# A change to a kernel

A Trainium2 kernel in raw Bass. Each change is traced through the code before it is run; then its result is given, and at the end why.

## The inputs

From the reference program:

~~~python
D_MODEL = 2048
BATCH = 1
SEQ = 256
DEPTH = 1
N_MIXERS = 3
D_FF = 4 * D_MODEL
D_PLE = 256
NORM_EPS = 1e-6
LN_EPS = 1e-5
NEG = -1e30
NSA_HEADS = 16
NSA_KV_HEADS = 4
NSA_HPG = NSA_HEADS // NSA_KV_HEADS
NSA_HEAD_DIM = D_MODEL // NSA_HEADS
NSA_CMP_LEN = 32
NSA_CMP_STRIDE = 16
NSA_CMP_HIDDEN = NSA_HEAD_DIM
NSA_SEL_LEN = 64
NSA_SEL_TOPK = 16
NSA_SEL_LOCAL = 2
NSA_WINDOW = 512
NSA_Q_BLOCK = 32
NSA_FORCE = 1e9
NSA_IN_WIDTH = NSA_HEADS * NSA_HEAD_DIM + 6 * NSA_KV_HEADS * NSA_HEAD_DIM + 3 * NSA_HEADS
CONV_WIDTH = 31
CONV_INNER = D_MODEL
GLA_HEADS = 4
GLA_DK = D_MODEL // 2 // GLA_HEADS
GLA_DV = D_MODEL // GLA_HEADS
GLA_GATE_RANK = 16
GLA_GATE_NORM = 16.0
GLA_CHUNK = 64
GLA_IN_WIDTH = 2 * GLA_HEADS * GLA_DK + 2 * GLA_HEADS * GLA_DV + GLA_GATE_RANK
MIX_WIDTH = D_MODEL
BLOCK = 128
EPS = 1e-6
SWA_HEADS = 16
SWA_KV_HEADS = 2
SWA_HEAD_DIM = 64
SWA_GROUP = SWA_HEADS // SWA_KV_HEADS
WINDOW = 128
REL_BUCKETS = 32
REL_MAX_DIST = 128
MLA_HEADS = 8
def setup_inputs(seed=0):
    out = dict(first_inputs(seed))
    for name, value in second_inputs(seed + 1).items():
        if name != "x":
            out[name + "_2"] = value
    return out
def setup_inputs(seed=0):
    import zlib
    import numpy as np
    out = dict(_drawn_inputs(seed))
    spreads = {}
    factors = {'norm_mix': 8.0,
     'norm_ffn': 3.435,
     'norm_ple': 200.0,
     'norm_final': 2.675,
     'nsa_cmp_pos_k': 8.0,
     'nsa_cmp_pos_v': 8.0,
     'b_mod_2': 3.643,
     'attn_norm_g_2': 8.0,
     'swa_sinks_2': 26.67,
     'rel_bias_2': 3.228,
     'mla_q_norm_g_2': 8.0,
     'mla_kv_norm_g_2': 8.0,
     'mlp_norm_g_2': 6.149,
     'final_norm_g_2': 21.9}
    for name, (base, spread) in spreads.items():
        noise = np.random.default_rng([zlib.crc32(name.encode()), seed]).standard_normal(out[name].shape)
        drawn = base * np.exp(spread * noise) if base else spread * noise
        out[name] = __import__('jax').numpy.asarray(drawn.astype(out[name].dtype))
    for name, factor in factors.items():
        out[name] = (out[name] * factor).astype(out[name].dtype)
    return out
~~~

## The kernel

This version passes the check below. Parts that the changes do not touch are left out, as marked.

~~~python
from contextlib import ExitStack, contextmanager
import concourse.bass as bass
from concourse import mybir
import numpy as np
F32 = mybir.dt.float32
F32R = mybir.dt.float32r
BF16 = mybir.dt.bfloat16
ALU = mybir.AluOpType
ACT = mybir.ActivationFunctionType
AX = mybir.AxisListType
P = 128
S = 256
D = 2048
T = S // P
KC = D // P
BANKS = KC // 2
NW = 512
NG = D // NW
# ... lines 19 to 28 left out
MLA_HEADS, Q_RANK, KV_RANK, NOPE, ROPE, VD = 8, 384, 128, 128, 64, 128
QK = NOPE + ROPE
GT = 3 * P
SLOTS = 4
# ... lines 33 to 40 left out
    def at(self, sem, ahead=0):
        v = self.n.get(sem, 0) + ahead
        return self.reg * self.per[sem] + v if self.reg is not None and self.per.get(sem) else v
    def next(self, sem, k=1):
        self.n[sem] = self.n.get(sem, 0) + k
        return self.at(sem)
@contextmanager
def loop(engine, counts, trips, per):
    before = dict(counts.n)
# ... lines 50 to 57 left out
def program(nc, a):
    with ExitStack() as ctx:
# ... lines 60 to 76 left out
        xs = place("xs", [P, KC, 2, S], F32R)
        h = place("h", [P, T, D])
        work = area(8192)
        half = place("half", [P, 4, S], at=work)
# ... lines 81 to 89 left out
        U = area(43008)
# ... lines 91 to 106 left out
        xn = place("xn", [P, T, D], at=U)
# ... lines 108 to 130 left out
        ident = place("ident", [P, P])
# ... lines 132 to 137 left out
        modcol = place("modcol", [P, 6, KC])
# ... lines 139 to 143 left out
        sumsq = place("sumsq", [P, T, 4])
        norm = place("norm", [P, 3, 4])
        affine = place("affine", [P, KC])
        angle = place("angle", [P, 2, T, ROPE // 2])
        sinks = place("sinks", [P, SWA_HEADS])
        eps = place("eps", [P, 2])
        sumsq2 = place("sumsq2", [P, T, 4])
        rinv = place("rinv", [P, 2 * T])
        COL = dict(mix=0, ffn=16, ple=32, attn=48, mlp=64, q=80, kv=83, b=P, k=P + 96, v=2 * P, c=2 * P + CMP_LEN)
# ... lines 153 to 156 left out
        ps = ctx.enter_context(nc.psum_tensor("ps", [P, 8, 512], F32))
# ... lines 158 to 160 left out
        def sem(name):
            return ctx.enter_context(nc.semaphore(name))
        landed = [sem(f"landed{i}") for i in range(SLOTS)]
        upper_ready, lower_ready, step_used = sem("upper_ready"), sem("lower_ready"), sem("step_used")
        direct_used = sem("direct_used")
        half_copied, evacuated = sem("half_copied"), sem("evacuated")
# ... lines 167 to 173 left out
        rows_turned, cols_ready, c_sigmoid, c_ready = sem("rows_turned"), sem("cols_ready"), sem("c_sigmoid"), sem("c_ready")
        bias_placed, bias_sum, bias_table, bias_stored = sem("bias_placed"), sem("bias_sum"), sem("bias_table"), sem("bias_stored")
        h_ready, squares, squares_v, mean_ready = sem("h_ready"), sem("squares"), sem("squares_v"), sem("mean_ready")
# ... lines 177 to 182 stand in the diff
        scaled_a, scaled_v, turned, x_upper, x_ready = sem("scaled_a"), sem("scaled_v"), sem("turned"), sem("x_upper"), sem("x_ready")
        mod_cols = sem("mod_cols")
        gain_landed, p_landed, p_turned, p_upper, p_ready = sem("gain_landed"), sem("p_landed"), sem("p_turned"), sem("p_upper"), sem("p_ready")
# ... lines 186 to 205 left out
        act_step, dve_step, pool_step = sem("act_step"), sem("dve_step"), sem("pool_step")
# ... lines 207 to 220 left out
        PIECES = [(0, 2 * NW), (2 * NW, NW), (3 * NW, NW)]
# ... lines 222 to 224 left out
        def std_steps(n):
            return [(0, 2, 0, n), (2, 2, 0, n)]
# ... lines 227 to 364 left out
            def link(op):
                op.then_inc(pool_step, 1)
                pool.wait_ge(pool_step, c.next(pool_step))
# ... lines 368 to 425 left out
        def _(act):
            c = Counts()
            st = dict(unit=0, step=0)
            def link(op):
                op.then_inc(act_step, 1)
                act.wait_ge(act_step, c.next(act_step))
            def split(K, N, spec, first):
                k0, nk, n0, nn = spec
                if first and st["unit"] == 0:
                    act.wait_ge(w_first, 16)
                    st["unit"] += 1
                elif first or st["step"] == 1:
                    slot = (st["unit"] - (not first)) % SLOTS
                    act.wait_ge(landed[slot], c.next(landed[slot], 16))
                    st["unit"] += first
                slot = (st["unit"] - 1) % SLOTS
                if st["step"] >= SLOTS:
                    act.wait_ge(step_used, c.at("steps", 1 - SLOTS))
                src = slot_view(raw, slot, K, N)[:, k0:k0 + nk, n0:n0 + nn]
                dst = slot_view(upper, st["step"] % SLOTS, nk, nn)
                nc.scalar.activation(dst, src, ACT.Copy).then_inc(upper_ready, 1)
                st["step"] += 1
                c.next("steps")
            def split_ahead(steps=SLOTS):
                for s in range(steps):
                    split(4, NW, std_steps(NW)[s % 2], s % 2 == 0)
# ... lines 452 to 456 left out
            def group_summed(ahead):
                act.wait_ge(step_used, c.at("steps", -ahead))
            def none(ahead):
                c.next("groups")
# ... lines 461 to 478 left out
            def square(t, i, o, n, sem_, sums=sumsq):
                out = summed[:].rearrange("p a s -> p (a s)")[:, 0:n]
                nc.scalar.activation(out, h[:, t, o:o + n], ACT.Square,
                                     accum_out=sums[:, t, i:i + 1]).then_inc(sem_, 1)
                act.wait_ge(sem_, c.next(sem_))
            def squares_ahead(load_roots=True):
                if load_roots:
                    link(nc.scalar.activation(norm[:, 1, 2:3], eps[:, 0:1], ACT.Sqrt))
                if st_groups():
                    act.wait_ge(evacuated, c.at("groups"))
                for i, (o, n) in enumerate(PIECES[:-1]):
                    square(0, i, o, n, act_step)
            def root():
                act.wait_ge(mean_ready, c.next(mean_ready))
                nc.scalar.activation(norm[:, 1, 0:2], norm[:, 0, 0:2], ACT.Sqrt, bias=eps[:, 0:1],
                                     scale=1.0 / D).then_inc(rms_ready, 1)
            def root_mean(first):
                first()
                square(0, len(PIECES) - 1, *PIECES[-1], squares)
                root()
                c.next(rstd_ready)
            def root_of(t):
                act.wait_ge(mean_ready, c.next(mean_ready))
                nc.scalar.activation(norm[:, 1, t:t + 1], norm[:, 0, t:t + 1], ACT.Sqrt, bias=eps[:, 0:1],
                                     scale=1.0 / D).then_inc(rms_ready, 1)
                c.next(rstd_ready)
            def square_sum(g):
                def f(ahead):
                    act.wait_ge(evacuated, c.at("groups"))
# ... lines 508 to 514 left out
            def roots_of_both():
                act.wait_ge(mean_ready, c.next(mean_ready))
                nc.scalar.activation(norm[:, 1, 0:2], norm[:, 0, 0:2], ACT.Sqrt, bias=eps[:, 1:2], scale=1.0 / D)
                nc.scalar.activation(norm[:, 1, 2:4], norm[:, 0, 2:4], ACT.Sqrt, bias=eps[:, 0:1],
                                     scale=1.0 / D).then_inc(rms_ready, 1)
                c.next(rstd_ready)
            def rescale(norms):
                for t in range(T):
                    if t:
# ... lines 524 to 544 stand in the diff
                    for k in (2 * b, 2 * b + 1):
                        src = ps[:, b0 + b % 4, S * (k % 2):S * (k % 2) + S]
                        if shift is None:
                            op = nc.scalar.activation(xs[:, k, 0, :], src, ACT.Copy, scale=gain[:, k:k + 1])
                        else:
# ... lines 550 to 555 stand in the diff
                        behind[b]()
            def st_groups():
                return c.n.get("groups", 0)
            def all_evacuated():
                act.wait_ge(evacuated, c.at("groups"))
# ... lines 561 to 567 left out
            def tile_squares(t, half_):
                def f():
# ... lines 570 to 575 left out
                    nc.scalar.activation(summed[:].rearrange("p a s -> p (a s)"), h[:, t, o:o + 2 * NW], ACT.Square,
                                         accum_out=sumsq[:, t, half_:half_ + 1]).then_inc(in_squares, 1)
# ... lines 578 to 583 left out
            to_features(vcol[:, COL["mix"]:COL["mix"] + KC], ahead=0,
                        behind={1: c_sigmoids, 3: tile_squares(0, 0), 4: tile_squares(1, 0), 5: tile_squares(0, 1), 6: last_squares_in})
# ... lines 586 to 688 left out
            def pin_upper(ahead):
                act.wait_ge(p_turned, 1)
                nc.scalar.activation(pin[:, :, 0, :], ps[:, 2, :].rearrange("p (k s) -> p k s", s=S),
                                     ACT.Copy).then_inc(p_upper, 1)
# ... lines 693 to 695 left out
            def upper_pair(b, bank):
                act.wait_ge(turned, c.next(turned))
                for k in (2 * b, 2 * b + 1):
                    op = nc.scalar.activation(xs[:, k, 0, :], ps[:, bank, S * (k % 2):S * (k % 2) + S], ACT.Copy,
                                              scale=vcol[:, COL["ffn"] + k:COL["ffn"] + k + 1])
                op.then_inc(x_upper, 1)
            def tile_squares(t, half_):
                o = half_ * 2 * NW
                nc.scalar.activation(summed[:].rearrange("p a s -> p (a s)"), h[:, t, o:o + 2 * NW], ACT.Square,
                                     accum_out=sumsq[:, t, half_:half_ + 1]).then_inc(row_squares, 1)
                act.wait_ge(row_squares, c.next(row_squares))
            def raw_features():
# ... lines 708 to 714 left out
                for s in range(8):
                    split(4, NW, std_steps(NW)[s % 2], s % 2 == 0)
                    if s in (0, 1, 6, 7):
                        b = s + 4 if s < 2 else s
                        upper_pair(b, bank + b % 2)
                    if s == 2:
                        none(0)
# ... lines 722 to 732 stand in the diff
                    if g or not start:
                        group(pending)
                    pending = [copy_half((p0 + g) % 2), upper_hidden(g)]
                for g in range(NG):
                    group(pending)
                    pending = [none]
            def ffn():
                p0 = st_groups() % 2
# ... lines 741 to 751 left out
            def first_embed():
                group_summed(NG - 1)
                nc.scalar.activation(embed[:, :, 0:NW], ps[:, e0:e0 + 2, :], ACT.Copy).then_inc(embed_out, 1)
# ... lines 755 to 759 left out
            def gate_of(g):
                def f(ahead):
                    group_summed(ahead)
                    act.wait_ge(evacuated, c.at("groups"))
# ... lines 764 to 777 left out
            def last_squares():
                junk = summed[:].rearrange("p a s -> p (a s)")
# ... lines 780 to 796 left out
            p0 = st_groups() % 2
# ... lines 798 to 801 left out
            def latent_roots(ahead):
                act.wait_ge(lat_squares, 1)
                nc.scalar.activation(norm[:, 1, 0:2], norm[:, 0, 0:2], ACT.Sqrt, bias=eps[:, 0:1], scale=1.0 / Q_RANK)
                nc.scalar.activation(norm[:, 1, 2:4], norm[:, 0, 2:4], ACT.Sqrt, bias=eps[:, 0:1],
                                     scale=1.0 / KV_RANK).then_inc(lat_rms, 1)
            def latent_upper(ahead):
                for k in range(4):
                    act.wait_ge(lat_turned, k // 2 + 1)
                    dst = cqs[:, k, 0, :] if k < 3 else ckvs[:, 0, 0, :]
                    op = nc.scalar.activation(dst, ps[:, 2 + k // 2, S * (k % 2):S * (k % 2) + S], ACT.Copy,
                                              scale=vcol[:, COL["q"] + k:COL["q"] + k + 1])
# ... lines 813 to 833 left out
            for s in range(2):
# ... lines 835 to 838 left out
                act.wait_ge(evacuated, c.at("groups"))
                if s == 0:
                    nc.scalar.activation(half[:], ps[:, 0:4, S:2 * S], ACT.Copy).then_inc(half_copied, 1)
                else:
                    nc.scalar.activation(half[:, 0, :], ps[:, 0, S:2 * S], ACT.Copy).then_inc(half_copied, 1)
                    nc.scalar.activation(half[:, 1:4, :], ps[:, 1:4, S:2 * S], ACT.Copy).then_inc(half_copied, 1)
                none(0)
                if s == 0:
                    for v in (1, 0):
# ... lines 848 to 851 left out
                        nc.scalar.activation(vb[:, :, 4 * v:4 * v + 4, :],
                                             ps[:, 4 + 2 * v:6 + 2 * v, :].rearrange("p t (h d) -> p t h d", d=VD),
                                             ACT.Copy).then_inc(v_stored, 1)
            heads_out(3, qn[:, 0:4, :].rearrange("p h s -> p (h s)"), 6, 2)
            heads_out(4, qn[:, 4:8, :].rearrange("p h s -> p (h s)"), 4, 2)
            attention(LATE_JOBS, len(NSA_JOBS), SCALE.get,
                      lambda: heads_out(5, qr[:].rearrange("p h s -> p (h s)"), 6, 2), ahead_of_last=2)
# ... lines 859 to 866 stand in the diff
            for i, (o, n) in enumerate(PIECES[:-1]):
                square(0, i, o, n, early_squares)
            none(0)
            act.wait_ge(tile_added, 1)
            square(0, len(PIECES) - 1, *PIECES[-1], squares)
            for t in range(T):
                root_of(t)
                act.wait_ge(rstd_ready, c.at(rstd_ready))
                act.wait_ge(pregained, t + 1)
                for i in range(2):
                    v = h[:, t, i * NW:(i + 1) * NW]
                    nc.scalar.activation(v, v, ACT.Copy, scale=norm[:, 2, t:t + 1]).then_inc(out_a, 1)
        @block.vector
        def _(dve):
            c = Counts()
            st = dict(unit=0, step=0, mod=0)
            def link(op):
                op.then_inc(dve_step, 1)
                dve.wait_ge(dve_step, c.next(dve_step))
            def split(K, N, spec, first):
                k0, nk, n0, nn = spec
                st["unit"] += first
                slot = (st["unit"] - 1) % SLOTS
                dve.wait_ge(upper_ready, c.next(upper_ready))
                src = slot_view(raw, slot, K, N)[:, k0:k0 + nk, n0:n0 + nn]
                up, low = (slot_view(x, st["step"] % SLOTS, nk, nn) for x in (upper, lower))
                nc.vector.tensor_tensor(low, src, up, ALU.subtract).then_inc(lower_ready, 1)
                st["step"] += 1
                c.next("steps")
# ... lines 896 to 920 left out
            def split_ahead(first, last):
                for s in range(first, last):
                    split(4, NW, std_steps(NW)[s % 2], s % 2 == 0)
# ... lines 924 to 932 left out
            def group_summed(ahead):
                dve.wait_ge(step_used, c.at("steps", -ahead))
            def done(op):
                op.then_inc(evacuated, 1)
                c.next("groups")
            def own_before():
                if c.n.get("groups", 0):
                    dve.wait_ge(evacuated, c.at("groups"))
# ... lines 941 to 945 left out
            def square(parity):
                def f(ahead):
                    dve.wait_ge(half_copied, c.next(half_copied))
                    done(nc.vector.tensor_tensor(summed[:], ps[:, 4 * parity:4 * parity + 4, 0:S], half[:], ALU.add))
                    own_before()
                    nc.vector.scalar_tensor_tensor(summed[:], summed[:], 0.0, summed[:], ALU.max,
                                                   ALU.mult).then_inc(squared, 1)
                return f
# ... lines 954 to 961 left out
            def add_rows(parity, g, gain=None, row_scale=None):
                def f(ahead):
                    group_summed(ahead)
                    hv = h[:, :, g * NW:(g + 1) * NW]
                    own_before()
                    if row_scale is not None:
                        for t in range(T):
                            op = nc.vector.scalar_tensor_tensor(hv[:, t], ps[:, 4 * parity + t, :], row_scale[:, t:t + 1], hv[:, t],
                                                                ALU.mult, ALU.add)
                        done(op)
                        return
                    if gain is None:
                        done(nc.vector.tensor_tensor(hv, rows_of(parity), hv, ALU.add))
                        return
                    gv = gain[:, g * NW:(g + 1) * NW].unsqueeze(1).to_broadcast([P, T, NW])
                    sv = half[:].rearrange("p (t a) s -> p t (a s)", t=T)
                    link(nc.vector.tensor_tensor(sv, rows_of(parity), gv, ALU.mult))
                    done(nc.vector.tensor_tensor(hv, sv, hv, ALU.add))
                return f
# ... lines 981 to 985 left out
            def square_piece(i, junk, sem_):
                o, n = PIECES[i]
                v = h[:, 1, o:o + n]
                nc.vector.tensor_tensor_reduce(junk[:, 0:n], v, v, 1.0, 0.0, ALU.mult, ALU.add,
                                               sumsq[:, 1, i:i + 1]).then_inc(sem_, 1)
                dve.wait_ge(sem_, c.next(sem_))
            half_flat = half[:].rearrange("p a s -> p (a s)")
            def squares_ahead(junk=half_flat):
                own_before()
                for i in range(len(PIECES) - 1):
                    square_piece(i, junk, squares_v)
            def mean(pieces):
                dve.wait_ge(squares, c.next(squares))
                nc.vector.tensor_reduce(norm[:, 0, 0:2], sumsq[:, :, 0:pieces], AX.X, ALU.add).then_inc(mean_ready, 1)
                dve.wait_ge(rms_ready, c.next(rms_ready))
                nc.vector.reciprocal(norm[:, 2, 0:2], norm[:, 1, 0:2]).then_inc(rstd_ready, 1)
                dve.wait_ge(rstd_ready, c.next(rstd_ready))
            def root_mean(first, junk=half_flat):
                first()
                square_piece(len(PIECES) - 1, junk, squares_v)
                mean(len(PIECES))
            def scale_tile(shift=None, gain=None):
                for q in range(4):
                    nc.vector.tensor_scalar(xn[:, 1, q * NW:(q + 1) * NW], h[:, 1, q * NW:(q + 1) * NW],
                                            norm[:, 2, 1:2], None, ALU.mult).then_inc(scaled_v, 1)
                if shift is not None:
                    nc.vector.scalar_tensor_tensor(affine[:], shift[1], 1.0, gain, ALU.add, ALU.mult).then_inc(mod_cols, 1)
                    dve.wait_ge(mod_cols, c.next(mod_cols))
# ... lines 1014 to 1020 stand in the diff
                            op = nc.vector.scalar_tensor_tensor(xs[:, k, 1, :], src, gain[:, k:k + 1], xs[:, k, 0, :],
                                                                ALU.mult, ALU.subtract)
                        else:
                            op = nc.vector.tensor_scalar(tmp[:, k % 2, :], src, affine[:, k:k + 1],
# ... lines 1025 to 1030 stand in the diff
                    if shift is not None:
                        dve.wait_ge(x_ready, c.at(x_ready, b + 1))
                    if b >= ahead:
                        split(4, NW, std_steps(NW)[b % 2], b % 2 == 0)
                    if behind and b in behind:
                        behind[b]()
                    if mods is not None and b in mods:
                        add_mod(mods[b])
                c.next(x_ready, BANKS)
            def mean_of(t):
                nc.vector.tensor_reduce(norm[:, 0, t:t + 1], sumsq[:, t, 0:len(PIECES)], AX.X, ALU.add).then_inc(mean_ready, 1)
                dve.wait_ge(rms_ready, c.next(rms_ready))
                nc.vector.reciprocal(norm[:, 2, t:t + 1], norm[:, 1, t:t + 1]).then_inc(rstd_ready, 1)
                dve.wait_ge(rstd_ready, c.next(rstd_ready))
            def final_norm(gain, bank):
                dve.wait_ge(gain_landed, 32)
                dve.wait_ge(early_squares, 2)
                o, n = PIECES[-1]
                for t in range(T):
                    nc.vector.tensor_tensor(h[:, t, 0:o], h[:, t, 0:o], gainlast[:, 0:o], ALU.mult).then_inc(pregained, 1)
# ... lines 1051 to 1057 stand in the diff
                    link(nc.vector.tensor_tensor(sv, ps[:, bank + t, :], gain[:, o:o + n], ALU.mult))
                    nc.vector.tensor_tensor(hv, sv, hv, ALU.add).then_inc(tile_added, 1)
                    if t == 0:
                        dve.wait_ge(squares, c.next(squares))
                    else:
                        dve.wait_ge(tile_added, 2)
                        square_piece(len(PIECES) - 1, half_flat, squares_v)
                    mean_of(t)
                    o1 = HALVES[0][1]
                    nc.vector.tensor_scalar(h[:, t, o1:o], h[:, t, o1:o], norm[:, 2, t:t + 1], None, ALU.mult).then_inc(out_v, 1)
# ... lines 1068 to 1080 left out
            def input_factor(ahead):
                dve.wait_ge(in_squares, 2 * T)
                nc.vector.tensor_reduce(norm[:, 0, 0:2], sumsq[:, :, 0:2], AX.X, ALU.add).then_inc(mean_ready, 1)
                dve.wait_ge(rms_ready, c.next(rms_ready))
# ... lines 1085 to 1230 left out
            def maxima(job, m, t):
                kind, i, b = job
                par, sb = m % 2, banks_of(kind)[0]
# ... lines 1234 to 1252 left out
            def attention(jobs, base, after_bias={}):
                for n in range(len(jobs)):
                    kind, i, b = jobs[n]
                    m, par = base + n, (base + n) % 2
# ... lines 1257 to 1275 left out
            def late_attention(jobs, base):
                for n in range(len(jobs)):
                    m, par = base + n, (base + n) % 2
# ... lines 1279 to 1282 left out
                    for t in range(T):
# ... lines 1284 to 1289 left out
                        if t == 0 and 2 <= n < 2 + SLOTS:
                            split(4, NW, std_steps(NW)[n % 2], n % 2 == 0)
                    op.then_inc(prob_ready, 1)
                for n in range(len(jobs) - 3, len(jobs)):
                    if n == len(jobs) - 1:
                        for step_ in range(2):
                            split(4, NW, std_steps(NW)[step_ % 2], step_ % 2 == 0)
# ... lines 1297 to 1308 stand in the diff
                    g = vcol[:, COL["ffn"] + k:COL["ffn"] + k + 1]
                    op = nc.vector.scalar_tensor_tensor(xs[:, k, 1, :], ps[:, bank, S * (k % 2):S * (k % 2) + S], g, xs[:, k, 0, :],
                                                        ALU.mult, ALU.subtract)
                op.then_inc(x_ready, 1)
                c.next(x_ready)
            def raw_features(p0, mods):
                bank = 4 * ((p0 + NG - 1) % 2) + 2
# ... lines 1316 to 1332 left out
            def row_scale_squared():
# ... lines 1334 to 1336 left out
                nc.vector.reciprocal(rinv[:, 0:T], rinv[:, T:2 * T]).then_inc(row_scales, 1)
                dve.wait_ge(row_scales, 1)
            def project(gain=None, mods=None, first=(), raw=False, first_step=SLOTS, **norm_args):
                p0 = st_par()
                for g in range(NG - 1 if raw else NG):
                    group([add_rows((p0 + g - 1) % 2, g - 1, gain)] if g else first,
                          mods=None if mods is None else mods + 2 * g, at=(3, 6) if g else (6, 7),
                          start=0 if g else first_step)
                if raw:
# ... lines 1346 to 1352 stand in the diff
                                        ALU.subtract).then_inc(p_ready, 1)
            project(mods=0, first=[nothing, nothing, pin_lower], raw=True)
            def quarter(pending, p0, gain, m, first_split=False):
                for g in range(NG):
                    if g or not first_split:
                        group(pending, mods=None if m is None else 8 + 2 * g)
                    pending = [square((p0 + g) % 2), lower_hidden(g)]
                for g in range(NG):
                    group(pending, mods=None if m is None else 2 * g, store=m if g == 0 else None)
                    pending = [add_rows((p0 + g) % 2, g, gain, rinv if m is not None else None)]
            def ffn(gain, modulated):
                p0 = st_par()
# ... lines 1365 to 1395 left out
            def gated(g):
                def f(ahead):
                    sv, hv = half[:].rearrange("p (t a) s -> p t (a s)", t=T), h[:, :, g * NW:(g + 1) * NW]
# ... lines 1399 to 1407 left out
            def regained(g):
                def f(ahead):
# ... lines 1410 to 1413 left out
                    hv = h[:, :, g * NW:(g + 1) * NW]
# ... lines 1415 to 1489 left out
            def latent_lower(ahead):
                for k in range(4):
                    dve.wait_ge(lat_upper, k // 2 + 1)
                    up, low = (cqs[:, k, j, :] if k < 3 else ckvs[:, 0, j, :] for j in range(2))
# ... lines 1494 to 1546 left out
            nc.vector.tensor_tensor(kn[:, 4, :], ps[:, 0, 0:S], half[:, 0, :], ALU.add).then_inc(kn_first, 1)
            dve.wait_ge(half_copied, c.next(half_copied))
            done(nc.vector.tensor_tensor(kn[:, 5:8, :], ps[:, 1:4, 0:S], half[:, 1:4, :], ALU.add))
            rotate_queries(1, 1)
            late_attention(LATE_JOBS, len(NSA_JOBS))
            dve.wait_ge(gain_row, 16 * 2)
# ... lines 1553 to 1559 stand in the diff
        @block.tensor
        def _(pe):
            c = Counts()
            st = dict(step=0)
            mm = nc.tensor.matmul
            def parity():
                return c.n.get("groups", 0) % 2
            def bank_free(p):
                if c.reg is not None or c.n.get("groups", 0) >= 2:
                    pe.wait_ge(evacuated, c.at("groups", -1))
                c.next("groups")
            def step(nk, nn, ready=None):
                if ready:
                    pe.wait_ge(*ready)
                pe.wait_ge(lower_ready, c.next(lower_ready))
                slot = st["step"] % SLOTS
                st["step"] += 1
                return slot_view(upper, slot, nk, nn), slot_view(lower, slot, nk, nn)
# ... lines 1578 to 1586 left out
            def columns(x, par, s, up, low):
# ... lines 1588 to 1604 left out
            def group(form, x, n=NW, ready=None, between=None):
                p = st["par"] = (st["par"] + 1) % 2
                bank_free(p)
                for s in range(8):
                    if ready:
                        ready(s)
                    up, low = step(2, n)
# ... lines 1612 to 1614 left out
            def group_apart(x):
                p = st["par"] = (st["par"] + 1) % 2
                bank_free(p)
                for s in range(4):
                    up, low = step(2, NW)
                    tokens(x, p, s, up, low).then_inc(step_used, 1)
                held = []
                for t in range(T):
                    for s in range(4, 8):
                        if t == 0:
                            held.append(step(2, NW))
                        up, low = held[s - 4]
                        for kk in range(2):
                            k = 2 * s + kk
                            op = rows(x, p, k, kk, up, low, False, k == KC - 1, (t,))
                        if t:
                            op.then_inc(step_used, 1)
                    if t == 0:
                        op.then_inc(tile_done, 1)
            st["par"] = 1
            def group_raw(form, x):
                p = st["par"] = (st["par"] + 1) % 2
                b0 = 4 * (1 - p)
                c.next("groups")
                def turn(b):
                    if b == 0:
                        pe.wait_ge(x_first, 16)
                    else:
                        pe.wait_ge(x_landed[b // 2], 16)
                    for k in (2 * b, 2 * b + 1):
                        for t in range(T):
                            o = S * (k % 2) + t * P
                            op = nc.tensor.transpose(ps[:, b0 + b % 4, o:o + P], h[:, t, k * P:(k + 1) * P], ident[:])
                    op.then_inc(turned, 1)
# ... lines 1649 to 1653 left out
                for s in range(8):
                    pe.wait_ge(x_ready, s + 1)
                    up, low = step(2, NW)
                    form(x, p, s, up, low).then_inc(step_used, 1)
# ... lines 1658 to 1661 left out
            def group_turned(form, norms, filler=None):
                p = st["par"] = (st["par"] + 1) % 2
                b0 = 4 * (1 - p)
                if filler is None:
                    if c.n.get("groups", 0):
                        pe.wait_ge(evacuated, c.at("groups"))
                    c.next("groups")
                scaled = 4 * (norms - 2)
                def turn(b):
                    if b % 2 == 0:
                        pe.wait_ge(scaled_a, scaled + b // 2 + 1)
                        pe.wait_ge(scaled_v, scaled + b // 2 + 1)
                    for k in (2 * b, 2 * b + 1):
                        for t in range(T):
                            o = S * (k % 2) + t * P
                            op = nc.tensor.transpose(ps[:, b0 + b % 4, o:o + P], xn[:, t, k * P:(k + 1) * P], ident[:])
                    op.then_inc(turned, 1)
                for b in range(4):
                    turn(b)
                if filler:
                    filler()
                    c.next("groups")
                for s in range(8):
                    pe.wait_ge(x_ready, BANKS * norms + s + 1)
                    up, low = step(2, NW)
# ... lines 1687 to 1692 stand in the diff
                for i in range(PARTS):
                    op = nc.tensor.transpose(ps[:, 2, i * P:(i + 1) * P], modacc[:, i * P:(i + 1) * P], ident[:])
                op.then_inc(mod_summed, 1)
            def keep_running(count):
                for _ in range(count):
                    mm(ps[:, 3, 0:P], flip[:], ident[:], start=True, stop=True)
# ... lines 1699 to 1701 left out
            nc.tensor.transpose(ps[:, 1, 0:KC], vrow[0:KC, 0, :], ident[0:KC, 0:KC]).then_inc(mix_turned, 1)
            def turn_c():
                pe.wait_ge(c_spread, 1)
                nc.tensor.transpose(ps[:, 6, 0:PARTS * KC], vrow[0:PARTS * KC, 4, :],
                                    ident[0:PARTS * KC, 0:PARTS * KC]).then_inc(c_turned_in, 1)
            def turn_vectors():
                pe.wait_ge(wide_ready, 1)
                pe.wait_ge(evacuated, 1)
# ... lines 1710 to 1938 left out
            def turn_raw(b):
                def f():
                    pe.wait_ge(evacuated, last_out if b >= 6 else last_out - 1 if b >= 4 else last_out - 2)
                    if b >= 2:
                        pe.wait_ge(x_ready, BANKS + b - 1)
# ... lines 1944 to 1947 left out
                    op.then_inc(turned, 1)
                return f
            def features_ready(s):
                pe.wait_ge(x_ready, BANKS + s + 1)
            group(tokens, xs, between={b: turn_raw(b) for b in range(6)})
            def quarter(norms, between, apart=False):
                for g in range(NG):
# ... lines 1955 to 1961 stand in the diff
                    def ready(s, g=g):
                        if g == 0 and s in (0, 6):
                            pe.wait_ge(hidden_ready, c.next(hidden_ready, 3 if s == 0 else 1))
                    if apart and g == NG - 1:
                        group_apart(hidden)
# ... lines 1967 to 1981 left out
            def embed_group(bank):
                up, low = step(2, NW)
# ... lines 1984 to 1990 left out
                op.then_inc(step_used, 1)
# ... lines 1992 to 2037 left out
            for g in range(3):
                st["par"] = (st["par"] + 1) % 2
                bank_free(st["par"])
                for nk in (2, 1):
                    up, low = step(nk, NW)
# ... lines 2043 to 2068 left out
            pe.wait_ge(evacuated, c.at("groups"))
            values(halves[0], 4).then_inc(step_used, 1)
            c.next("groups")
            pe.wait_ge(evacuated, c.at("groups"))
            keys(halves[1]).then_inc(step_used, 1)
# ... lines 2074 to 2084 left out
            def turn_rotated():
                pe.wait_ge(heads_copied, 3)
                pe.wait_ge(roped, T)
                for j in range(MLA_HEADS // 2):
                    for t in range(T):
                        o = S * (j % 2) + t * P
                        op = nc.tensor.transpose(ps[:, 6 + j // 2, o:o + P],
                                                 qrope[:, t, 2 * j:2 * j + 2, :].rearrange("p h d -> p (h d)"), ident[:])
                op.then_inc(heads_turned, 1)
            def queries_stored():
                pe.wait_ge(heads_copied, 5)
# ... lines 2096 to 2103 stand in the diff
        "nsa_cmp_w2_v", "c_2", "w_mod_2", "b_mod_2", "attn_norm_g_2", "w_in_2", "swa_sinks_2", "rel_bias_2",
        "mla_q_norm_g_2", "w_uq_2", "mla_kv_norm_g_2", "w_ukv_2", "w_out_2", "mlp_norm_g_2", "w_ff1_2", "w_ff2_2",
        "final_norm_g_2"]
def shape_constants():
# ... lines 2108 to 2132 left out
~~~

## The check

Each version is built for the chip and then run in the instruction-level simulator with its race detector on. The run must end, and the outputs must be finite and agree with the reference within bounds. A version can fail by a data race, a semaphore race, a deadlock, NaN or inf, wrong values, a read of memory that it has not written, or a refusal by the build. The simulator fills memory that was never written with NaN and refuses most reads of bytes that still belong to an earlier tile.

## Change 1, to the kernel above

~~~diff
--- before.py
+++ after.py
@@ -177,6 +177,7 @@
         rms_ready, rstd_ready = sem("rms_ready"), sem("rstd_ready")
         h_squared, gained, h_rescaled = sem("h_squared"), sem("gained"), sem("h_rescaled")
         row_squares, row_scales = sem("row_squares"), sem("row_scales")
+        first_added = sem("first_added")
         tile_summed, embed_out = sem("tile_summed"), sem("embed_out")
         tile_done, tile_added, early_squares, pregained = sem("tile_done"), sem("tile_added"), sem("early_squares"), sem("pregained")
         out_a, out_v = sem("out_a"), sem("out_v")
@@ -524,21 +525,21 @@
                         act.wait_ge(scaled_v, 4 * norms)
                     nc.scalar.activation(h[:, t, :], h[:, t, :], ACT.Copy,
                                          scale=norm[:, 2, 2 + t:3 + t]).then_inc(h_rescaled, 1)
-            def to_features(gain, shift=None, ahead=SLOTS, behind_scales=None, behind=None):
-                if not behind:
+            def scale(t, q):
+                nc.scalar.activation(xn[:, t, q * NW:(q + 1) * NW], h[:, t, q * NW:(q + 1) * NW], ACT.Copy,
+                                     scale=norm[:, 2, t:t + 1]).then_inc(scaled_a, 1)
+            def to_features(gain, shift=None, ahead=SLOTS, behind_scales=None, behind=None, apart=False):
+                if not behind and not apart:
                     act.wait_ge(rstd_ready, c.at(rstd_ready))
                 b0 = 4 * ((st_groups() + 1) % 2)
-                def scale(q):
-                    nc.scalar.activation(xn[:, 0, q * NW:(q + 1) * NW], h[:, 0, q * NW:(q + 1) * NW], ACT.Copy,
-                                         scale=norm[:, 2, 0:1]).then_inc(scaled_a, 1)
-                if not behind:
-                    scale(0)
-                    scale(1)
+                if not behind and not apart:
+                    scale(0, 0)
+                    scale(0, 1)
                 if behind_scales:
                     behind_scales()
                 for b in range(BANKS):
-                    if b in (1, 3) and not behind:
-                        scale((b + 3) // 2)
+                    if b in (1, 3) and not behind and not apart:
+                        scale(0, (b + 3) // 2)
                     if b == 0 and shift is not None:
                         act.wait_ge(mod_cols, c.next(mod_cols))
                     act.wait_ge(turned, c.next(turned))
@@ -550,6 +551,8 @@
                             op = nc.scalar.activation(xs[:, k, 0, :], src, ACT.Identity, scale=gain[:, k:k + 1],
                                                       bias=shift[:, k:k + 1])
                     op.then_inc(x_upper, 1)
+                    if b in (1, 2) and apart:
+                        scale(1, b + 1)
                     if b >= ahead:
                         split(4, NW, std_steps(NW)[b % 2], b % 2 == 0)
                     if behind and b in behind:
@@ -722,11 +725,6 @@
                         act.wait_ge(evacuated, c.at("groups"))
                     if s >= 3 and s < 7:
                         tile_squares((s - 3) % 2, (s - 3) // 2)
-            def norm_behind(pending=none, load_roots=True):
-                squares_ahead(load_roots)
-                split_ahead()
-                pending(SLOTS)
-                root_mean(all_evacuated)
             raw_features()
             def quarter(pending, p0, start):
                 for g in range(NG):
@@ -859,8 +857,21 @@
             group(start=SLOTS + 2)
             for g in range(1, NG):
                 group([none])
-            norm_behind()
-            to_features(affine[:], modcol[:, 3, :])
+            link(nc.scalar.activation(norm[:, 1, 2:3], eps[:, 0:1], ACT.Sqrt))
+            act.wait_ge(evacuated, c.at("groups"))
+            square(0, 0, *PIECES[0], act_step)
+            square(0, 1, *PIECES[1], squares)
+            split(4, NW, std_steps(NW)[0], True)
+            root_of(0)
+            split(4, NW, std_steps(NW)[1], False)
+            act.wait_ge(rstd_ready, c.at(rstd_ready))
+            for q in range(4):
+                scale(0, q)
+            split(4, NW, std_steps(NW)[0], True)
+            none(0)
+            root_of(1)
+            act.wait_ge(rstd_ready, c.at(rstd_ready))
+            to_features(affine[:], modcol[:, 3, :], ahead=SLOTS - 1, apart=True)
             ffn()
             link(nc.scalar.activation(norm[:, 1, 2:3], eps[:, 0:1], ACT.Sqrt))
             act.wait_ge(evacuated, c.at("groups"))
@@ -1014,7 +1025,10 @@
             def to_features(gain, shift=None, ahead=SLOTS - 1, mods=None, behind=None):
                 b0 = 4 * ((c.n.get("groups", 0) + 1) % 2)
                 for b in range(BANKS):
-                    dve.wait_ge(x_upper, c.next(x_upper))
+                    if shift is None:
+                        dve.wait_ge(x_upper, c.next(x_upper))
+                    else:
+                        dve.wait_ge(turned, c.at(x_ready, b + 1))
                     for k in (2 * b, 2 * b + 1):
                         src = ps[:, b0 + b % 4, S * (k % 2):S * (k % 2) + S]
                         if shift is None:
@@ -1025,6 +1039,7 @@
                                                          shift[0][:, k:k + 1], ALU.mult, ALU.add)
                     if shift is not None:
                         link(op)
+                        dve.wait_ge(x_upper, c.next(x_upper))
                         op = nc.vector.tensor_tensor(xs[:, 2 * b:2 * b + 2, 1, :], tmp[:], xs[:, 2 * b:2 * b + 2, 0, :],
                                                      ALU.subtract)
                     op.then_inc(x_ready, 1)
@@ -1051,7 +1066,7 @@
                 dve.wait_ge(pregained, T)
                 for t in range(T):
                     if t == 0:
-                        dve.wait_ge(tile_done, 1)
+                        dve.wait_ge(tile_done, 2)
                     else:
                         group_summed(0)
                     sv, hv = half[:, 2 * t:2 * t + 2, :].rearrange("p a s -> p (a s)"), h[:, t, o:o + n]
@@ -1297,12 +1312,44 @@
                     mix_lower(jobs, n)
             attention(NSA_JOBS, 0, {0: both_ahead})
             st_par = lambda: c.n["groups"] % 2
-            def norm_behind(pending, junk, shift=None, gain_cols=None):
-                squares_ahead(junk)
-                split_ahead(0, SLOTS - 1)
-                pending(SLOTS - 1)
-                root_mean(own_before, junk)
-                scale_tile(shift, gain_cols)
+            def tile_rows(t, parity, gain):
+                o = (NG - 1) * NW
+                sv, hv = half[:, 2 * t:2 * t + 2, :].rearrange("p a s -> p (a s)"), h[:, t, o:]
+                link(nc.vector.tensor_tensor(sv, ps[:, 4 * parity + t, :], gain[:, o:], ALU.mult))
+                return nc.vector.tensor_tensor(hv, sv, hv, ALU.add)
+            def tile_square(t):
+                o, n = PIECES[-1]
+                nc.vector.tensor_tensor_reduce(xn[:, 1, 0:n], h[:, t, o:], h[:, t, o:], 1.0, 0.0, ALU.mult, ALU.add,
+                                               sumsq[:, t, len(PIECES) - 1:len(PIECES)]).then_inc(squares_v, 1)
+                dve.wait_ge(squares_v, c.next(squares_v))
+            def tile_mean(t):
+                nc.vector.tensor_reduce(norm[:, 0, t:t + 1], sumsq[:, t, 0:len(PIECES)], AX.X, ALU.add).then_inc(mean_ready, 1)
+            def tile_factor(t):
+                dve.wait_ge(rms_ready, c.next(rms_ready))
+                nc.vector.reciprocal(norm[:, 2, t:t + 1], norm[:, 1, t:t + 1]).then_inc(rstd_ready, 1)
+                dve.wait_ge(rstd_ready, c.next(rstd_ready))
+            def norm_by_tile(parity, gain, shift, gain_cols):
+                squares_ahead(xn[:, 1, :])
+                nc.vector.scalar_tensor_tensor(affine[:], shift[1], 1.0, gain_cols, ALU.add, ALU.mult).then_inc(mod_cols, 1)
+                dve.wait_ge(mod_cols, c.next(mod_cols))
+                dve.wait_ge(tile_done, 1)
+                tile_rows(0, parity, gain).then_inc(first_added, 1)
+                dve.wait_ge(first_added, 1)
+                tile_square(0)
+                dve.wait_ge(squares, c.next(squares))
+                tile_mean(0)
+                split_ahead(0, 1)
+                tile_factor(0)
+                split_ahead(1, 2)
+                group_summed(2)
+                done(tile_rows(1, parity, gain))
+                own_before()
+                tile_square(1)
+                tile_mean(1)
+                tile_factor(1)
+                for q in range(2):
+                    nc.vector.tensor_scalar(xn[:, 1, q * NW:(q + 1) * NW], h[:, 1, q * NW:(q + 1) * NW],
+                                            norm[:, 2, 1:2], None, ALU.mult).then_inc(scaled_v, 1)
             def lower_pair(b, bank):
                 dve.wait_ge(x_upper, c.next(x_upper))
                 for k in (2 * b, 2 * b + 1):
@@ -1346,7 +1393,7 @@
                     raw_features(p0, mods + 2 * (NG - 1))
                     row_scale_squared()
                     return
-                norm_behind(add_rows((p0 + NG - 1) % 2, NG - 1, gain), junk=xn[:, 1, :], **norm_args)
+                norm_by_tile((p0 + NG - 1) % 2, gain, **norm_args)
             def pin_lower(ahead):
                 dve.wait_ge(p_upper, 1)
                 nc.vector.tensor_tensor(pin[:, :, 1, :], ps[:, 2, :].rearrange("p (k s) -> p k s", s=S), pin[:, :, 0, :],
@@ -1553,7 +1600,7 @@
             dve.wait_ge(h_rescaled, T)
             shift = (modcol[:, 3, :], modcol[:, 4, :])
             project(gain1, first_step=SLOTS + 2, shift=shift, gain_cols=vcol[:, COL["mlp"]:COL["mlp"] + KC])
-            to_features(None, shift)
+            to_features(None, shift, ahead=2)
             ffn(gain2, False)
             squares_ahead()
             final_norm(gain2, 4 * st_par())
@@ -1687,6 +1734,36 @@
                     form(xs, p, s, up, low).then_inc(step_used, 1)
                     if s + 4 < BANKS:
                         turn(s + 4)
+            def group_turned_apart(form, norms):
+                p = st["par"] = (st["par"] + 1) % 2
+                b0 = 4 * (1 - p)
+                scaled = 4 * (norms - 2)
+                def turn(b, tiles):
+                    for k in (2 * b, 2 * b + 1):
+                        for t in tiles:
+                            o = S * (k % 2) + t * P
+                            op = nc.tensor.transpose(ps[:, b0 + b % 4, o:o + P], xn[:, t, k * P:(k + 1) * P], ident[:])
+                    return op
+                pe.wait_ge(scaled_a, scaled + 1)
+                turn(0, (0,))
+                pe.wait_ge(scaled_a, scaled + 2)
+                turn(2, (0,))
+                turn(3, (0,))
+                pe.wait_ge(evacuated, c.at("groups"))
+                c.next("groups")
+                turn(1, (0,))
+                for b in range(4):
+                    if b % 2 == 0:
+                        pe.wait_ge(scaled_v, scaled + b // 2 + 1)
+                    turn(b, (1,)).then_inc(turned, 1)
+                for s in range(8):
+                    pe.wait_ge(x_ready, BANKS * norms + s + 1)
+                    up, low = step(2, NW)
+                    form(xs, p, s, up, low).then_inc(step_used, 1)
+                    if s + 4 < BANKS:
+                        if s % 2 == 0:
+                            pe.wait_ge(scaled_a, scaled + 5 + s // 2)
+                        turn(s + 4, range(T)).then_inc(turned, 1)
             def sum_mod(wait, before=-1):
                 pe.wait_ge(mod_added, wait)
                 pe.wait_ge(evacuated, c.at("groups", before))
@@ -1955,7 +2032,7 @@
                     if g == 0 and norms == 1:
                         group(columns, xs, ready=features_ready, between={2: turn_raw(6), 3: turn_raw(7)})
                     elif g == 0 and norms is not None:
-                        group_turned(columns, norms)
+                        group_turned_apart(columns, norms)
                     else:
                         group(columns, xs)
                 for g in range(NG):
@@ -2096,8 +2173,9 @@
             pe.wait_ge(kn_first, 1)
             attention(LATE_JOBS, len(NSA_JOBS), turn_rotated, queries_stored)
             product_behind(LATE_JOBS, len(NSA_JOBS), {**{s: NSA_G + 1 + s for s in range(5)}, 6: NSA_G + 6}, 2)
-            for g in range(1, NG):
+            for g in range(1, NG - 1):
                 group(tokens, xs)
+            group_apart(xs)
             ffn(4, False)
 _INS = ["x", "p", "norm_mix", "norm_ffn", "norm_ple", "norm_final", "ffn_w1", "ffn_w2", "ple_w_proj", "ple_w_gate",
         "nsa_w_in", "nsa_w_out", "nsa_cmp_pos_k", "nsa_cmp_w1_k", "nsa_cmp_w2_k", "nsa_cmp_pos_v", "nsa_cmp_w1_v",
~~~

### Trace

1. Hunks in order.
 - New semaphore `first_added`.
 - ACT: `scale(t, q)` is hoisted. `to_features` gains `apart`, with `scale(1, b + 1)` after banks 1 and 2. `norm_behind` goes, and the late norm is written out tile by tile.
 - DVE `to_features`: with a shift it waits on `turned` before reading PSUM, and on `x_upper` only before the subtract.
 - `final_norm` waits `tile_done` 2 instead of 1.
 - DVE `norm_by_tile` replaces `norm_behind`; `to_features` gets `ahead=2`.
 - PE: `group_turned_apart` is new and replaces `group_turned` in `quarter`. The last projection group becomes `group_apart(xs)`.

2. Last projection group. `group_apart` runs four steps on both tiles, then takes steps 4 to 7 into `held`, which is exactly SLOTS = 4 slots. Tile 0 finishes with `tile_done`; tile 1 then increments `step_used` per step. Could PE hold slots that another engine needs in order to feed step 7? Splitting step 7 needs `step_used` of step 3, which `tokens` increments before the held phase. No cycle. One call replaces one `group`, so the group count is unchanged.

3. `tile_done`. It reaches 1 here and 2 in the later `apart` group. `dve.wait_ge(tile_done, 1)` in `norm_by_tile` and `dve.wait_ge(tile_done, 2)` in `final_norm` match those values.

4. Tile 0 on DVE. `tile_rows(0)` reads bank 4q (q is that group's parity) while PE accumulates tile 1 into bank 4q+1, so the banks differ. `sv` is linked before the add, and `first_added` precedes `tile_square(0)`. `sumsq[:, 0, 0]` and `[0, 1]` come from ACT, which waits on piece 0 before issuing piece 1 with `squares`; `[0, 2]` comes from DVE and is waited through `squares_v`. `tile_mean(0)` follows both waits, so all three are written.

5. Handshake. ACT runs split 0, `root_of(0)`, split 1, waits for rstd, scales tile 0, split 2, `root_of(1)`, waits for rstd. DVE runs `tile_mean(0)`, split 0, `tile_factor(0)`, split 1, `group_summed(2)`, tile 1 rows, `tile_mean(1)`, `tile_factor(1)`. ACT's split 0 needs `step_used` of held step 4, and PE's tile-1 pass waits on nothing from DVE. Between them the two sides advance `mean_ready`, `rms_ready` and `rstd_ready` twice each, and each second increment follows a wait on the first exchange. No wait can be met by the wrong increment.

6. Split counts for the next group. ACT makes 3 ahead, then b = 3..7 gives 5, in total 8. The third uses spec 0 with first=True, right for step 2; b=3 uses spec 1. DVE makes 2 ahead, then b = 2..7 gives 6, in total 8. `group_summed(2)` subtracts exactly the two steps already split, so it waits for all of the projection's steps.

7. Scaled tiles against transposes. Printed `norms=1` features use `x_ready` from BANKS up, so the late call is the third block; `norms` = 2 and `scaled` = 0 agree with the `4 * (norms - 2)` form.
 - `turn(0, (0,))` reads k 0 and 1, in q 0, after `scaled_a` 1. `turn(2)` and `turn(3)` read k 4..7, in q 1, after 2.
 - Tile 1, b 0 and 1, need DVE's q 0 (`scaled_v` 1); b 2 and 3 need q 1 (`scaled_v` 2).
 - s=0 waits `scaled_a` 5, which is `scale(1, 2)` issued after ACT's b=1. s=2 waits 6, which is `scale(1, 3)` after b=2. Banks 4 and 5 read q 2, banks 6 and 7 read q 3.
 Could s=0 block ACT's b=1? PE has already issued `turned` for b 0..3, so ACT gets through b=2 alone. It closes.

8. Overwriting the accumulators. The new `b0` equals 4q, so transposes land in the banks just used. `turn(0, (0,))` writes bank 4q after `scaled_a`, which follows rstd, which follows `first_added`: DVE has read it. Bank 4q+1 is written only after `evacuated` reaches the group count, that is, after `done(tile_rows(1, ...))`. Banks 4q+2 and 4q+3 are not used by `tokens`.

9. `xn` aliases U. `xn[:, 0, :]` is now written before `tile_rows(1)` reads `gain`. Does the gain row lie in the first 8192 bytes of U? Its placement is left out, so no fault can be shown. DVE junk uses columns 0:1024 of `xn[:, 1]`, while ACT writes columns 1024 up, so those are disjoint. `tile_square(1)` completes before DVE's scale writes the same columns.

10. `dve.wait_ge(turned, c.at(x_ready, b + 1))`. DVE's `x_ready` count is 16 after two feature passes, and printed `turned` increments go one per bank, 8 per pass: 17 for b=0, 24 for b=7. The target is right. Reuse of a bank by `turn(s + 4)` waits `x_ready`, which follows both DVE's read and its `x_upper` wait, so neither reader is overwritten.

11. Does the same line let ACT and DVE read one PSUM bank together? Yes: both may start on bank b0 + b%4 after `turned`. The Trainium skill's PSUM page says even read-with-read on a bank and quadrant collides on the chip. The check here is the simulator and its race detector. Both accesses are reads of settled data, no write is unordered, and values cannot differ there unless the tool models that collision. This remains the open risk.

12. Subtract and `tmp`. The subtract follows `link(op)` and the `x_upper` wait, so `tmp` and `xs[..., 0, :]` are complete; the next write of `tmp` follows the `x_ready` wait. That order holds.

13. Weighing. Counts, slots, parities and write orders agree, with no certain fault on the printed lines. The riskiest new access is DVE's PSUM read beside ACT's, whose data is closed by the `turned` wait before it and the `x_ready` wait after it. The forecast is a pass, with a data race report on that bank as the main alternative.

Verdict before the run: it passes the check (chance of passing: 64 in 100).

### Result

The version failed with a data race.

~~~text
PsumBankConflict: PSUM bank conflict (core 0): Activation READ(ps) and the earlier DVE READ(ps) both use PSUM bank 0, partitions 0-31, and nothing orders them: the earlier instruction is DVE instruction #1145 and engine Activation is only synchronized with DVE instructions through #1143.
Prior Instruction I-5970 : DVE TensorScalarPtr out=[dt.float32@tmp_126_set+256:[[512, 128], [1, 256]]] in=[dt.float32@ps_set+256:[[4096, 128], [1, 256]], dt.float32@affine_117_set+1:[[16, 128], [1, 1]], dt.float32@modcol_109_set+1:[[96, 128], [1, 1]]] op0=AluOpType.mult reverse0=False op1=AluOpType.add reverse1=False apply_transpose=False is_tensor_scalar_addr=False is_scalar_tensor_tensor=False is_tensor_tensor_scan=False negate_second_output=False  update:S[dve_step]++1
Current Instruction I-3058 : ACT Activation wait:S[turned]>=25 out=[dt.float32r@xs_52_set:[[8192, 128], [1, 256]]] in=[dt.float32@ps_set:[[4096, 128], [1, 256]], dt.float32@modcol_109_set:[[96, 128], [1, 1]], dt.float32@affine_117_set:[[16, 128], [1, 1]], 0] func=ActivationFunctionType.Identity 
~~~

## Trying a fix

Step 11 found it: ACT's `turned` >= 25 read and DVE instruction #1145 share PSUM bank 0, with ACT ordered only through #1143. The repair must make DVE's read follow ACT's, so the `x_upper` wait returns ahead of it; the `turned` branch goes.

~~~diff
--- before.py
+++ after.py
@@ -1026,8 +1026,5 @@
                 b0 = 4 * ((c.n.get("groups", 0) + 1) % 2)
                 for b in range(BANKS):
-                    if shift is None:
-                        dve.wait_ge(x_upper, c.next(x_upper))
-                    else:
-                        dve.wait_ge(turned, c.at(x_ready, b + 1))
+                    dve.wait_ge(x_upper, c.next(x_upper))
                     for k in (2 * b, 2 * b + 1):
                         src = ps[:, b0 + b % 4, S * (k % 2):S * (k % 2) + S]
@@ -1040,5 +1037,4 @@
                     if shift is not None:
                         link(op)
-                        dve.wait_ge(x_upper, c.next(x_upper))
                         op = nc.vector.tensor_tensor(xs[:, 2 * b:2 * b + 2, 1, :], tmp[:], xs[:, 2 * b:2 * b + 2, 0, :],
                                                      ALU.subtract)
~~~

`x_upper` rises after ACT's second read of bank b, so DVE reads that bank only afterwards; ACT's next read there follows `turned`, which PE raises after `x_ready`. Each bank still takes one `x_upper` count, and ACT's banks 0 to 2 need nothing from DVE, so no cycle appears. Tile-by-tile norm and split transposes stay. The remaining risk is a later fault hidden by this stop, such as ACT's late `scale(1, b + 1)` or the `tile_done` pair. A pass is likely. Chance of passing: 85 in 100.

The patched version passed the check.

The run confirms that the order cures the conflict in the check; the patched version was not run on a chip. It gives up the overlap of DVE's `tensor_scalar` with ACT on one bank; the tile-by-tile norm stays. The forecast's "need nothing from DVE" is false: ACT waits `mod_cols`, and `turned` follows `scaled_v`. In the printed late pass DVE raises both before its first `x_upper` wait, so that adds no cycle; the caller of the earlier shifted pass is left out. The forecast's "must" is also too strict: ACT's read ordered behind DVE's would keep the two apart as well.

## Why change 1 failed

The deciding rule is in the Trainium skill's PSUM page: two engines must not access one bank and quadrant at once, reads included. It measured ScalarE-read with VectorE-read raising `PSUM_COLLISION` and returning wrong data on trn2, so overlapping reads could give wrong data on a chip too (not run for this kernel). Before the change, DVE's leading `x_upper` wait kept its read behind ACT's second activation of the bank.

The trace in hindsight. The forecast was wrong at step 11. It found the two engines reading "bank b0 + b%4 after `turned`" and cited the collision rule, then set it aside because "both accesses are reads of settled data". The check does report a PSUM bank conflict between reads. Step 13 repeated the mistake: neither `turned` nor `x_ready` separates ACT's reads from DVE's reads of the same transposes in a bank; `turned` keeps both reads behind the transposes, and `x_ready` keeps the next use of the bank behind both.

Step 7 took `norms` = 2 and `scaled` = 0. The printed call is `ffn(4, False)`; its body is left out, but 4 is likely `norms`, so `scaled` would be 8 and the waits `scaled_a` 9, 10, 13 and 14, and `scaled_v` 9 and 10. Step 10's count of 16 would then be 32, and its 17 to 24 would be 33 to 40, for the late pass. The order arguments of both steps stand.

The message's `modcol` operands lie in row 0, where the late call uses row 3 as its shift. The fault was therefore reported, likely, in an earlier shifted pass, which shares the edited function and which the trace did not consider.

To carry over. When a wait moves or goes so that two engines can reach the same PSUM bank in the same 32-partition quadrant at once, check that something orders the two accesses, even if both only read. Check it for every caller of the shared function.
